# A change to a kernel

A Trainium2 kernel in raw Bass. Each change is traced through the code before it is run; then its result is given, and at the end why.

## The inputs

From the reference program:

~~~python
D_MODEL = 1024
BATCH = 1
SEQ = 256
DEPTH = 2
DEC_BATCH = 8
DEC_SEQ = 8
PAST_LEN = 256
PAGE_SIZE = 128
MIX_W = D_MODEL // 2
HG_DK = 128
HG_HEADS = MIX_W // HG_DK
HG_DV = MIX_W // HG_HEADS
HG_CHUNK = 64
NSA_HD = 64
NSA_HEADS = MIX_W // NSA_HD
NSA_KV_HEADS = 2
NSA_GROUP = NSA_HEADS // NSA_KV_HEADS
KV_W = NSA_KV_HEADS * NSA_HD
CMP_BLOCK = 32
CMP_STRIDE = 16
SLC_BLOCK = 64
TOP_N = 16
WINDOW = 512
WIN_QBLOCK = 128
SLC_QBLOCK = 64
ROPE_THETA = 500000.0
ROPE_DIM = NSA_HD // 4
D_FF = ((8 * D_MODEL // 3) + 127) // 128 * 128
CONV_W = 3
N_BRANCH = 2
NORM_EPS = 1e-6
NEG_INF = -1e30
LB_FLOOR = 1e-30
FORCE_SCORE = 1e9
IN_SIZES = (MIX_W, MIX_W, MIX_W, MIX_W, MIX_W, KV_W, KV_W, KV_W, KV_W, KV_W, KV_W, 3 * NSA_HEADS, N_BRANCH * D_MODEL)
kernel_name = 'hgrn2_nsa_convffn_hybrid_step'
~~~

The reference program's inputs, by name, type and shape:

~~~text
x_prompt: float32 [1, 256, 1024]
x_sample: float32 [8, 8, 1024]
cache_cmp_kv: float32 [2, 20, 128, 2, 2, 64]
cache_slc_kv: float32 [2, 20, 128, 2, 2, 64]
cache_win_kv: float32 [2, 8, 256, 2, 2, 64]
state_hgrn: float32 [2, 8, 4, 128, 128]
state_conv: float32 [2, 8, 2, 2816]
page_table: int32 [8, 2]
norm_mix: float32 [2, 1024]
w_in: float32 [2, 1024, 5400]
hg_lower: float32 [2, 512]
hg_norm: float32 [2, 128]
cmp_pe: float32 [2, 2, 32, 64]
cmp_w1: float32 [2, 2, 32, 64, 64]
cmp_w2: float32 [2, 2, 64, 64]
w_branch: float32 [2, 2, 512, 1024]
w_out: float32 [2, 1024, 1024]
norm_ffn: float32 [2, 1024]
w_gate_up: float32 [2, 1024, 5632]
conv_w: float32 [2, 3, 2816]
conv_b: float32 [2, 2816]
w_down: float32 [2, 2816, 1024]
norm_final: float32 [1024]
~~~

## The kernel

This version passes the check below. Parts that the changes do not touch are left out, as marked.

~~~python
from contextlib import ExitStack
import concourse.bass as bass
from concourse import mybir
F32 = mybir.dt.float32
F32R = mybir.dt.float32r
I32 = mybir.dt.int32
ALU = mybir.AluOpType
ACT = mybir.ActivationFunctionType
AX = mybir.AxisListType
P = 128
D, DEPTH, SEQ, NSEQ, STEPS, PAST = 1024, 2, 256, 8, 8, 256
PAGE, NPAGE, POOLN = 128, 2, 20
MIX, HH, HD = 512, 4, 128
NH, KVH, GRP, ND = 8, 2, 4, 64
KD = D // P
SMP = NSEQ * STEPS
T = SEQ + SMP
# ... lines 18 to 20 left out
NCB = 15
# ... lines 22 to 25 left out
SCALE = ND ** -0.5
C_HQ, C_HF, C_HI, C_HG, C_NQ, C_KC, C_KS, C_GT, C_MG = 0, 512, 1024, 1536, 2048, 2560, 2816, 3328, 3352
TM = [P, P, SMP]
# ... lines 29 to 32 left out
DOWN = [[6, 6, 6, 4], [6, 8, 8]]
# ... lines 34 to 48 left out
LAST_USE = {"par": "cst", "w_kvc": "kvc2", "w_kvn": "kvn2", "w_nq": "nq3", "w_hf": "hf3",
# ... lines 50 to 55 left out
SPLIT = [(_b, _a, KD) for _b in BY_HEAD for _a in range(2)]
# ... lines 57 to 66 left out
SPLIT += [(f"ff{j // JPB}", j % JPB, KD) for j in range(NJ)]
DNU = len(SPLIT)
for _mh in range(2):
    for _n, _kn in enumerate(DOWN[_mh]):
# ... lines 71 to 81 stand in the diff
    out += [(f"wo{m}", "V") for m in range(KD)]
    for j in range(NJ):
        out += [(f"g{j}", "V"), (f"u{j}", "V")]
    return out + [(f"dn0_{m}", "V") for m in range(4)]
# ... lines 86 to 124 left out
    def __init__(self, plan, banks, full, emptied, before=None):
        self.no = {name: n for n, (name, _) in enumerate(plan)}
        self.plan, self.banks, self.full, self.emptied, self.before = plan, banks, full, emptied, before
# ... lines 128 to 147 left out
        self.eng, self.count, self.last = eng, {}, None
    def up(self, sem):
        self.count[sem.name] = self.count.get(sem.name, 0) + 1
        self.last = (sem, self.count[sem.name])
        return sem, 1
# ... lines 153 to 163 left out
def hybrid_step(nc, x_prompt, x_sample, cache_cmp, cache_slc, cache_win, state_hgrn, state_conv, page_table, norm_mix,
# ... lines 165 to 168 left out
    with ctx:
        def sb(name, cols, dt=F32):
            return ctx.enter_context(nc.sbuf_tensor(name, [P, cols], dt))
        def sem(name):
            return ctx.enter_context(nc.semaphore(name))
# ... lines 174 to 179 left out
        mixb_at = (nc.sbuf_base + 31) // 32 * 32
        mixb = sb("mixb", 14592)
        attb_at = (nc.sbuf_base + 31) // 32 * 32
        attb = sb("attb", 4608)
        work_at = (nc.sbuf_base + 31) // 32 * 32
# ... lines 185 to 191 left out
        stok = work[:, 4744:6280].rearrange("p (i c) -> p i c", i=3)
# ... lines 193 to 203 left out
        rs = work[:, 7936:7936 + T]
# ... lines 205 to 211 left out
        rsc = sb("rsc", 8)
# ... lines 213 to 215 left out
        def con(name, rows=P):
            a, b = CONST[name]
            return cst_all[0:rows, a:b]
        ident, ones = con("ident"), con("ones")
# ... lines 220 to 228 left out
        vH = part(mixb, 7680, 3 * MIX).rearrange("p (i c) -> p i c", i=3)
# ... lines 230 to 240 left out
        sq = part(mixb, 0, KD * T).rearrange("p (k t) -> p k t", k=KD)
        ring_r = nc.alloc_sbuf_tensor_at("ring_low", [P, NSLOT * SLOT], F32R, offset=ring_at)
        work_r = nc.alloc_sbuf_tensor_at("work_parts", [P, 7936], F32R, offset=work_at)
        oN_low = part(work_r, 0, 4 * T).rearrange("p (m t) -> p m t", m=4)
        m_low = nc.alloc_sbuf_tensor_at("merged_low", [P, KD * T], F32R, offset=attb_at)[:, :].rearrange(
            "p (k t) -> p k t", k=KD)
        act_r = nc.alloc_sbuf_tensor_at("act_parts", [P, 2 * NJ * T], F32R, offset=mixb_at)
        h_low = nc.alloc_sbuf_tensor_at("h_low", [P, KD * T], F32R, offset=hT_at)[:, :].rearrange(
            "p (k t) -> p k t", k=KD)
        h_high = part(work_r, 1280 + 2 * UNIT_COLS, KD * T).rearrange("p (k t) -> p k t", k=KD)
        oH_low, oH_high, oN_high = (part(act_r, at, 4 * T).rearrange("p (m t) -> p m t", m=4)
# ... lines 252 to 257 stand in the diff
        def cmp_rows(s):
            return cmpT[:, :, :, s, :].rearrange("p j x n -> p x n j")
        def cmp_bank(bank):
            return bank[:, :].rearrange("p (x n j) -> p x n j", x=4, j=8)
# ... lines 262 to 264 left out
        probs = [part(*at, 4 * 512).rearrange("p (r w k) -> p r w k", r=GRP, w=2) for at in ((attb, 0), (mixb, 11520))]
        probT = part(attb, 2048, 4 * 512).rearrange("p (x c) -> p x c", x=4)
        probTc = part(attb, 4096, 512)
        sprobs = [part(*at, 512).rearrange("p (w k) -> p w k", w=2) for at in ((attb, 1280), (work, 1280))]
        snews = [part(*at, 2 * SMP).rearrange("p (w k) -> p w k", w=2) for at in ((attb, 1792), (work, 1792))]
        sprobTs = [part(*at, 512).rearrange("p (x c) -> p x c", x=4) for at in ((attb, 1920), (work, 1920))]
# ... lines 271 to 290 left out
        def unit_high(u):
            b, _, n = SPLIT[u]
            at = 1280 + UNIT_COLS * (u % 2)
# ... lines 294 to 299 left out
        landed = [sem(f"ring_landed{s}") for s in range(NSLOT)]
        pro_full, pro_x, lb_in, lb_exp = sem("pro_full"), sem("pro_x"), sem("lower_in"), sem("lower_exp")
        xin_in, y_stored = sem("x_in"), sem("y_stored")
        end_full, end_act, end_dve = sem("end_full"), sem("end_emptied_by_act"), sem("end_emptied_by_dve")
        end_h, end_sq, end_ax, end_rs_act = sem("end_h"), sem("end_squares"), sem("end_ax"), sem("end_rs_act")
        end_ax_act, end_ax_dve = sem("end_ax_emptied_by_act"), sem("end_ax_emptied_by_dve")
        end_rs_ready, eps_ready = sem("end_rs_ready"), sem("eps_ready")
        spare, half_read, zeros_ready = sem("spare"), sem("first_half_read"), sem("zeros_ready")
        first_consts_in, consts_in, copied = sem("first_consts_in"), sem("consts_in"), sem("window_copied")
        def lsem(name):
            return [sem(f"{name}_{l}") for l in range(DEPTH)]
        state_stored = [lsem("state_stored0"), lsem("state_stored1")]
        down_read, kv_stored, m_hi = lsem("down_unit_read"), lsem("keys_and_values_stored"), lsem("merged_high")
        m_lo, w_high, w_low = lsem("merged_low_ready"), lsem("weights_high"), lsem("weights_low")
        h_hi, h_lo, stored = lsem("h_high"), lsem("h_low_ready"), lsem("outputs_stored")
        mm_full, mm_act, mm_dve = lsem("mm_full"), lsem("mm_emptied_by_act"), lsem("mm_emptied_by_dve")
        ax_full, ax_act, ax_dve = lsem("ax_full"), lsem("ax_emptied_by_act"), lsem("ax_emptied_by_dve")
        squares, rs_ready, h_ready = lsem("squares"), lsem("rs_ready"), lsem("h_ready")
        entry_hi, entry_lo = lsem("entry_high"), lsem("entry_low")
        x_ready, squares_x = lsem("x_ready"), lsem("squares_of_new_x")
        k_roped, rows_ready = lsem("k_roped"), lsem("compressor_rows_ready")
        q_ready, hid_ready, sig_ready = lsem("q_ready"), lsem("hidden_ready"), lsem("sigmoid_ready")
        mul_ready, ql_ready, kl_ready = lsem("hgrn_inputs_ready"), lsem("q_level_ready"), lsem("k_level_ready")
# ... lines 323 to 328 stand in the diff
        cvo_ready = lsem("cvo_ready")
        on_hi, oh_hi, on_ready = sem("on_high"), sem("oh_high"), sem("on_parts_ready")
        dve_step, act_step, pool_step = sem("dve_step"), sem("act_step"), sem("pool_step")
        squares_added, prm_ready = sem("first_squares_added"), sem("params_ready")
# ... lines 333 to 338 stand in the diff
        for l in range(DEPTH):
            MM.append(Banks(MM_PLAN, mmb, mm_full[l], {"A": mm_act[l], "V": mm_dve[l]}, MM[-1] if l else None))
            AXR.append(Banks(AX_PLAN, axb, ax_full[l], {"A": ax_act[l], "V": ax_dve[l]}, AXR[-1] if l else PRO))
# ... lines 342 to 347 left out
        down_units = [u for u, (b, _, _) in enumerate(SPLIT) if b[:2] == "dn"]
# ... lines 349 to 371 left out
        def _(sp):
# ... lines 373 to 380 left out
            def load(b, lay):
# ... lines 382 to 442 left out
                elif b.startswith("dn"):
                    mh, n = int(b[2]), int(b[4:])
                    k0, kn = sum(DOWN[mh][:n]), DOWN[mh][n]
# ... lines 446 to 509 left out
            def layer(lay):
                nonlocal L
                L = lay
                for n, b in enumerate(BLOCKS):
                    stores_before(b, lay)
                    if n + NSLOT < NBLK or lay + 1 < DEPTH:
                        if b == "cmp":
                            sp.wait_ge(rows_ready[L], NSEQ)
                        elif b in LAST_USE:
                            R = MM[L] if LAST_USE[b] in MM[L].no else AXR[L]
                            sp.wait_ge(*R.filled(LAST_USE[b]))
# ... lines 521 to 532 left out
            sp.dma_start(y_s.rearrange("b s c -> (b s) c"), yout[0:SMP, 2, :]).then_inc(y_stored, 16)
# ... lines 534 to 539 left out
        def _(pe):
            L = 0
            def begin(R, name):
                w = R.vacant(name)
                if w:
                    pe.wait_ge(*w)
                return R.bank(name)
            def mm(out, lhsT, rhs, start, stop):
                return nc.tensor.matmul(out, lhsT, rhs, start=start, stop=stop)
            def tr(out, in_):
                return nc.tensor.transpose(out, in_, ident[0:in_.shape[0], 0:in_.shape[0]])
            def params_turned(l):
                pe.wait_ge(*landed_at("par", l))
                s = slot("par")
                bank = begin(MM[l], "par")
                tr(bank[:, 0:105], s[0:105, 0:P])
                tr(bank[:, P:P + 32], s[0:32, P:2 * P]).then_inc(mm_full[l], 1)
# ... lines 557 to 567 stand in the diff
                w = kt_of("w_kvc", KD, 280)
                bank = begin(MM[L], f"kvc{i}")
                for k in range(KD):
                    if i == 0:
                        pe.wait_ge(h_ready[L], k + 1)
                    if i < 2:
                        last = mm(bank[:, 0:256], hT[:, k, i:SEQ:2], w[:, k, 0:256], k == 0, k == KD - 1)
                    else:
                        for g in range(2):
                            last = mm(bank[SMP * g:SMP * g + SMP, 0:140], hT[:, k, SEQ:T], w[:, k, 140 * g:140 * g + 140],
                                      k == 0, k == KD - 1)
                for k in range(KD if i < 2 else 0):
                    last = mm(bank[0:TM[i], 256:280], hT[:, k, P * i:P * i + TM[i]], w[:, k, 256:280], k == 0,
# ... lines 581 to 588 left out
            def end_sums(tiles):
                bank = begin(END_AX, "sums") if tiles[0] == 0 else END_AX.bank("sums")
                for k in tiles:
                    pe.wait_ge(end_sq, k + 1)
                    for i in (0, 2, 1):
                        last = mm(bank[0:TM[i], i:i + 1], sq[:, k, P * i:P * i + TM[i]], ones[:, 0:1], k == 0 and i == 0,
# ... lines 595 to 597 left out
            def turned_back(half, tiles):
                for i in range(3):
                    n = 3 * half + i
                    R = end_ring(n)
                    bank = begin(R, f"y{n}") if tiles[0] == 4 * half else R.bank(f"y{n}")
                    for k in tiles:
                        pe.wait_ge(end_h, k + 1)
                        last = tr(bank[0:TM[i], P * (k % 4):P * (k % 4) + P], hT[:, k, P * i:P * i + TM[i]])
                    if tiles[-1] == 4 * half + 3:
                        last.then_inc(R.full, 1)
# ... lines 608 to 628 stand in the diff
            def plain(w, c0):
                return lambda v, k: v[:, k, c0:c0 + P]
            def column_states():
                s = slot("par")
# ... lines 633 to 635 left out
                last.then_inc(ax_full[L], 1)
            def rows_turned(q):
                name = f"cc{q}" if q < NSEQ else "cp"
                bank = begin(AXR[L], name)
                pe.wait_ge(rows_ready[L], q + 1)
                for x in range(4):
                    last = tr(bank[:, P * x:P * x + P], craw[:, q, P * x:P * x + P])
# ... lines 643 to 648 stand in the diff
                high = part(work_r, 1280 + UNIT_COLS * (u % 2), UNIT_COLS).rearrange("p (k c) -> p k c", k=4)
                for i in range(3):
                    bank = begin(MM[L], f"{name}{i}") if half == 0 else MM[L].bank(f"{name}{i}")
# ... lines 652 to 659 stand in the diff
                    last.then_inc(half_read, 1)
# ... lines 661 to 672 stand in the diff
                split_tile(MM[L], f"nq{m}", u, m % 2, h_high, h_low)
            def out_gate(h, l):
                if h == 0:
                    pe.wait_ge(*landed_at("w_hg", l))
                w = kt_of("w_hg", KD, 512)
                feature_tile(f"hg{h}", w, plain(w, P * h))
            def split_gate(m, y):
                u = MGU + (m - 4 if m < 6 else m - 2)
                pe.wait_ge(w_low[L], u + 1)
                split_tile(MM[L], f"mg{'ab'[y]}{m}", u, y, h_high, h_low)
# ... lines 683 to 685 left out
            def inner_part(bank, c, h):
                rows = slice(64 * (c % 2), 64 * (c % 2) + 64)
                return mm(bank[rows, P * h:P * h + P], acc[rows, c // 2, h, :], vH[rows, c // 2, P * h:P * h + P], h == 0,
                          c == 0 and h == HH - 1)
            def state_part(bank, c, h):
                rows = slice(64 * (c % 2), 64 * (c % 2) + 64)
                return mm(bank[rows, P * h:P * h + P], qL[:, h, S1 * c:S1 * c + S1], sP[:, c - 1, h, :], False,
                          h == HH - 1)
            def prompt_outputs():
# ... lines 695 to 704 left out
                last.then_inc(ax_full[L], 1)
                for h in range(HH):
                    last = state_part(banks[1], 3, h)
                last.then_inc(ax_full[L], 1)
            def sample_outputs(l):
                for y in range(2):
                    bank = begin(AXR[L], f"os{y}")
                    for h in range(HH):
# ... lines 713 to 715 left out
                        for j in range(4):
                            at = h * T + SEQ + STEPS * (4 * y + j)
                            mm(bank[32 * j:32 * j + 32, P * h:P * h + P], qL_flat[:, at:at + 32], s0[:, h % 2, 4 * y + j, :],
                               h == 0, False)
                    for h in range(HH):
                        for j in range(4):
                            at = STEPS * (4 * y + j)
                            last = mm(bank[32 * j:32 * j + STEPS, P * h:P * h + P], acc[0:SMP, 2, h, at:at + STEPS],
                                      vH[0:SMP, 2, P * h:P * h + P], False, h == HH - 1)
                    last.then_inc(ax_full[L], 1)
            def state_deltas(h):
                pe.wait_ge(vx_ready[L], h + 1)
                for y in range(2):
                    bank = begin(AXR[L], f"ds{'ab'[y]}{h}")
                    rows = slice(32 * y, 32 * y + 32)
# ... lines 731 to 750 left out
            def level(kk):
# ... lines 752 to 758 left out
                for h in range(HH):
                    for c in range(4):
                        at = (c // 2) * 256 + h * S1
# ... lines 762 to 806 left out
            def values(n):
# ... lines 808 to 821 left out
                last.then_inc(ax_full[L], 1)
            def sample_scores(n, hb, g):
# ... lines 824 to 829 left out
                last.then_inc(ax_full[L], 1)
# ... lines 831 to 837 left out
                last.then_inc(ax_full[L], 1)
            def sample_turned(n):
# ... lines 840 to 844 left out
                last.then_inc(ax_full[L], 1)
# ... lines 846 to 848 left out
                tr(bank[0:NCB, 2 * P:3 * P], pcb[n % 2][:, 0:NCB]).then_inc(ax_full[L], 1)
            def sample_values(n, hb, g):
# ... lines 851 to 856 left out
                for w in range(2):
                    mm(out, snewT[0:SMP, w, :], stok[0:SMP, 2, 256 * w + P + 64 * g:256 * w + P + 64 * g + 64], w == 0,
# ... lines 859 to 866 left out
                last.then_inc(ax_full[L], 1)
            def sample_rows_turned(hb):
                bank = begin(AXR[L], f"ovt{hb}")
                pe.wait_ge(*AXR[L].emptied_at(f"ov{5 + 2 * hb}"))
                tr(bank[:, 0:P], orow[:, :]).then_inc(ax_full[L], 1)
            def layer(l):
                nonlocal L
# ... lines 874 to 882 stand in the diff
                        row_scales()
                if l == 0:
                    pe.wait_ge(consts_in, 32)
# ... lines 886 to 894 left out
                token_rows("hi", HIU, 0)
                level(3)
                token_rows("hi", HIU, 1)
# ... lines 898 to 906 left out
                for m in range(4):
                    bank = begin(AXR[L], f"nqr{m}")
                    pe.wait_ge(*MM[L].emptied_at(f"nq{m}"))
                    mm(bank[:, 0:T], con("perm"), qraw[:, m, :], True, True).then_inc(ax_full[L], 1)
                for x in range(2):
# ... lines 912 to 916 left out
                    last.then_inc(ax_full[L], 1)
# ... lines 918 to 929 left out
                for j in range(16):
                    for v in range(2):
                        rows = cmpT[:, j % 8, 2 * v:2 * v + 2, :, j // 8:j // 8 + NCB].rearrange(
                            "p g s n -> p (g s) n")
                        last = mm(banks[v][64 * v:64 * v + 64, 0:2 * NCS * NCB], w1[:, v, j, :], rows, j == 0, j == 15)
                        if j == 15:
                            last.then_inc(ax_full[L], 1)
# ... lines 937 to 988 left out
                for hb in range(2):
# ... lines 990 to 1002 left out
                    for c in (2 * hb, 2 * hb + 1):
# ... lines 1004 to 1007 left out
                        rows = slice(64 * (c % 2), 64 * (c % 2) + 64)
# ... lines 1009 to 1064 left out
                for u in down_units:
                    b, a, kn = SPLIT[u]
                    mh, n = int(b[2]), int(b[4:])
                    R = (MM[L], AXR[L])[mh]
# ... lines 1069 to 1080 left out
                    tiles = [(k0 + kk, m) for kk in range(kn) for m in range(4)]
# ... lines 1082 to 1120 left out
        def _(sc):
            L = 0
            def A(out, in_, f, **kw):
                return nc.scalar.activation(out, in_, f, **kw)
            st = Steps(sc)
            def norm(st, bank):
                sc.wait_ge(*bank[1])
                A(rs[:, 0:T], bank[0][:, 0:T], ACT.Ln, bias=epsb[:, 0:1], scale=1.0 / D).then_inc(*st.up(ax_act[L]))
                sc.wait_ge(*st.settled())
                A(rs[:, 0:T], rs[:, 0:T], ACT.Exp, scale=-0.5).then_inc(*st.up(rs_ready[L]))
            def square_of_x(l, k, sem):
                if l:
                    sc.wait_ge(down_read[l - 1], 1 + max(n for n, u in enumerate(down_inner) if SPLIT[u][0] == "dn1_1"))
                sc.wait_ge(*x_tile(l, k))
                A(sq[:, k, :], xT[:, k, :], ACT.Square).then_inc(sem, 1)
            def entry_high(l, k):
                sc.wait_ge(*x_tile(l, k))
                sc.wait_ge(prm_ready, l + 1)
                A(h_high[:, k, :], xT[:, k, :], ACT.Copy, scale=prm[:, k:k + 1]).then_inc(*st.up(entry_hi[l]))
            def split(u, l):
# ... lines 1141 to 1147 left out
                A(unit_high(u), unit_of(u, ring), ACT.Copy).then_inc(*st.up(w_high[l]))
            def layer(l):
# ... lines 1150 to 1152 left out
                def take(R, name):
                    sc.wait_ge(*R.filled(name))
                    return R.bank(name)
# ... lines 1156 to 1159 left out
                for h in range(HH):
                    sc.wait_ge(*MM[L].emptied_at(f"hf{h}"))
                    A(kH[:, h, :], pH[:, h, :], ACT.Sigmoid, scale=-1.0)
# ... lines 1163 to 1170 left out
                def pair_rows(q, src):
                    A(craw[:, q, :].rearrange("p (x a d) -> p x a d", x=4, a=2),
                      src.rearrange("p a (x d) -> p x a d", x=4), ACT.Copy).then_inc(*st.up(rows_ready[L]))
                sc.wait_ge(*landed_at("cmp", l))
                sc.sem_inc(spare, 1)
                for q in range(NSEQ):
                    pair_rows(q, slot("cmp").rearrange("p (s a c) -> p s a c", s=NSEQ, a=2)[:, q])
# ... lines 1178 to 1183 stand in the diff
                        A(cmp_rows(q), cmp_bank(bank), ACT.Copy).then_inc(*st.up(ax_act[L]))
                cached_rows(range(4))
                split(HIU + 1, l)
                split(KVU, l)
# ... lines 1188 to 1201 stand in the diff
                    if i < 2:
                        A(gts[:, i, :], bank[:, 256:280], ACT.Sigmoid)
                        A(ctok[:, i, :], bank[:, 0:256], ACT.Copy).then_inc(*st.up(mm_act[L]))
                    else:
                        A(gts[0:SMP, i, :], bank[SMP:P, 116:140], ACT.Sigmoid)
                        A(ctok[0:SMP, i, 140:256], bank[SMP:P, 0:116], ACT.Copy)
                        A(ctok[0:SMP, i, 0:140], bank[0:SMP, 0:140], ACT.Copy).then_inc(*st.up(mm_act[L]))
                    if i == 1:
# ... lines 1210 to 1212 left out
                        A(ktn[:, 0, :], bank[:, 0:T], ACT.Copy).then_inc(*st.up(ax_act[L]))
                        bank = take(AXR[L], "cp")
                        A(cmp_rows(NSEQ), cmp_bank(bank), ACT.Copy).then_inc(*st.up(ax_act[L]))
                take(AXR[L], "hidk")
                bank = take(AXR[L], "hidv")
                for v, name in enumerate(("hidk", "hidv")):
                    rows = slice(64 * v, 64 * v + 64)
                    A(hbias[rows, 0:1], AB(name)[rows, 300:301], ACT.Copy).then_inc(*st.up(act_step))
                sc.wait_ge(*st.settled())
                for v, name in enumerate(("hidk", "hidv")):
                    rows = slice(64 * v, 64 * v + 64)
                    A(hid[rows].rearrange("p g s n -> p (g s n)"), AB(name)[rows, 0:2 * NCS * NCB],
                      ACT.Gelu_apprx_tanh, bias=hbias[rows, 0:1]).then_inc(*st.up(hid_ready[L]))
# ... lines 1226 to 1231 left out
                def merge_gate(m, y):
# ... lines 1233 to 1235 left out
                    A(mgs[:, m % MGB, :] if y else merged[:, m, :], bank[:, 0:T], ACT.Sigmoid).then_inc(*st.up(mm_act[L]))
# ... lines 1237 to 1240 left out
                A(kraw.rearrange("p s n -> p (s n)"), bank[:, 0:NCS * NCB], ACT.Copy).then_inc(*st.up(kraw_ready))
                sc.wait_ge(*st.settled())
                sc.sem_inc(*st.up(ax_act[L]))
                for n in range(3):
                    bank = take(AXR[L], f"vc{n}")
                    A(vc[0:NCB, 3 * n:3 * n + 3].rearrange("p s g d -> p (s g d)"), bank[0:NCB, 0:6 * ND],
                      ACT.Copy).then_inc(*st.up(ax_act[L]))
                sc.wait_ge(ql_ready[L], len(LEVELS) + 1)
                for h in (0, 2):
                    bank = take(AXR[L], f"krt{h}")
                    A(krP[:, h].rearrange("p i d -> p (i d)"), bank[:, 0:256], ACT.Copy)
                    A(krS[0:SMP, h, :], bank[0:SMP, 256:384], ACT.Copy).then_inc(*st.up(ax_act[L]))
                def turned(n):
                    for x in range(0, 2 * (UNITS[n][0] + 1), 2):
                        bank = take(AXR[L], f"tp{n}_{x}")
                        A(probT[:, x, :], bank[:, :], ACT.Copy).then_inc(*st.up(ax_act[L]))
                    bank = take(AXR[L], f"tpc{n}")
                    A(probTc[0:NCB, :], bank[0:NCB, :], ACT.Copy).then_inc(*st.up(ax_act[L]))
                def unit_exp(n):
# ... lines 1260 to 1263 left out
                    for e in range(4):
                        for w in range(2):
                            c = 4 * (w + 1) + e
                            last = A(prob[:, e, w, 0:nk], prob[:, e, w, 0:nk], ACT.Exp, bias=nm[:, c:c + 1],
                                     scale=SCALE, accum_out=sm[:, c:c + 1])
# ... lines 1269 to 1412 left out
            for n in range(0, 6, 2):
                R = end_ring(n)
                sc.wait_ge(*R.filled(f"y{n}"))
                half, i = n // 3, n % 3
                A(yout[0:TM[i], i, 512 * half:512 * half + 512], R.bank(f"y{n}")[0:TM[i], :], ACT.Copy,
                  scale=rsc[0:TM[i], i:i + 1]).then_inc(R.emptied["A"], 1)
        @block.vector
        def _(ve):
# ... lines 1421 to 1446 left out
            V.tensor_copy(pro[:, :], PRO.bank("low")[:, 0:16]).then_inc(pro_x, 1)
# ... lines 1448 to 1471 left out
            def layer(l):
# ... lines 1473 to 1477 left out
                def take(R, name):
                    ve.wait_ge(*R.filled(name))
                    return R.bank(name)
# ... lines 1481 to 1555 left out
                def unit_reduce(n):
# ... lines 1557 to 1561 left out
                    for e in range(4):
# ... lines 1563 to 1567 left out
                        last.then_inc(*st.up(ax_dve[L]))
# ... lines 1569 to 1581 left out
                def unit_turned(n):
                    i, rp = UNITS[n]
                    for x in range(1, 2 * (i + 1), 2):
                        bank = take(AXR[L], f"tp{n}_{x}")
                        V.tensor_copy(probT[:, x, :], bank[:, :]).then_inc(*st.up(ax_dve[L]))
                def unit_out(n):
                    i, rp = UNITS[n]
                    bank = take(AXR[L], f"ov{n}")
                    V.tensor_copy(oN[:, 2 * rp:2 * rp + 2, P * i:P * i + P],
                                  bank[:, 0:256].rearrange("p (r q) -> p r q", r=2)).then_inc(*st.up(ax_dve[L]))
# ... lines 1592 to 1602 left out
                def forget_in(h):
                    bank = take(MM[L], f"hf{h}")
                    V.tensor_tensor(pH[:, h, :], bank[:, 0:T], rs[:, 0:T], ALU.mult).then_inc(*st.up(mm_dve[L]))
                def forget(h):
                    ve.wait_ge(sig_ready[L], h + 1)
                    V.tensor_scalar(pH[:, h, :], pH[:, h, :], lbl[:, 4 + h:5 + h], lbl[:, h:h + 1], ALU.mult, ALU.add)
                    V.tensor_scalar(kH[:, h, :], kH[:, h, :], lbl[:, 4 + h:5 + h], None, ALU.mult).then_inc(
                        *st.up(mul_ready[L]))
                def query_in(h):
                    bank = take(MM[L], f"hq{h}")
                    V.tensor_tensor(qH[:, h, :], bank[:, 0:T], rs[:, 0:T], ALU.mult).then_inc(*st.up(mm_dve[L]))
                def query(h):
                    ve.wait_ge(sig_ready[L], HH + h + 1)
                    V.scalar_tensor_tensor(qH[:, h, :], qH[:, h, :], HD ** -0.5, sgq[:, h, :], ALU.mult,
                                           ALU.mult).then_inc(*st.up(mul_ready[L]))
# ... lines 1618 to 1623 stand in the diff
                        forget(h - 1)
                    if h % 2:
                        split(2 + h // 2, l)
                for h in range(HH):
# ... lines 1628 to 1635 stand in the diff
                        query(h - 1)
                    if h == 1:
                        split(4, l)
                query(HH - 1)
# ... lines 1640 to 1642 left out
                for kk in range(len(LEVELS)):
                    if kk > 1:
                        level_q(kk)
                    if kk < 2:
                        raw_query(kk)
                    if kk == 2:
                        raw_query(2)
                        split(HIU, l)
# ... lines 1651 to 1656 stand in the diff
                            V.scalar_tensor_tensor(hT[:, k, :], xT[:, k, :], prm[:, k:k + 1], rs[:, 0:T], ALU.mult,
# ... lines 1658 to 1663 stand in the diff
                ve.sem_inc(*st.up(ql_ready[L]))
                for m in range(4):
                    bank = take(AXR[L], f"nqr{m}")
                    V.tensor_tensor(qT[:, m, :], bank[:, 0:T], con("sinq"), ALU.mult).then_inc(*st.up(ax_dve[L]))
                bank = take(AXR[L], "kt1")
                V.tensor_copy(ktn[:, 1, :], bank[:, 0:T]).then_inc(*st.up(ax_dve[L]))
                for m in range(4):
                    link(V.tensor_tensor(qraw[:, m, :], qraw[:, m, :], con("cosq"), ALU.mult))
                    V.tensor_tensor(qT[:, m, :], qT[:, m, :], qraw[:, m, :], ALU.add).then_inc(*st.up(q_ready[L]))
# ... lines 1673 to 1675 left out
                V.tensor_tensor(kt1, rot, con("scmp").unsqueeze(1).to_broadcast([P, NCS, NCB]), ALU.mult).then_inc(
                    *st.up(ax_dve[L]))
                link(V.tensor_tensor(kt2, kraw, con("ccmp").unsqueeze(1).to_broadcast([P, NCS, NCB]), ALU.mult))
                V.tensor_tensor(kcT[:, :, :], kt1, kt2, ALU.add).then_inc(*st.up(kc_ready))
                for h in (1, 3):
                    bank = take(AXR[L], f"krt{h}")
                    V.tensor_copy(krP[:, h].rearrange("p i d -> p (i d)"), bank[:, 0:256])
                    V.tensor_copy(krS[0:SMP, h, :], bank[0:SMP, 256:384]).then_inc(*st.up(ax_dve[L]))
# ... lines 1684 to 1703 left out
                def sample_rows_out(hb):
                    bank = take(AXR[L], f"ovt{hb}")
                    t0 = SEQ + 4 * STEPS * hb
                    V.tensor_copy(oN[:, :, t0:t0 + 4 * STEPS].rearrange("p r (b s) -> p b r s", b=4),
                                  bank[:, 0:P].rearrange("p (b r s) -> p b r s", b=4, r=GRP)).then_inc(*st.up(ax_dve[L]))
                for hb in range(2):
                    for x in (1, 3) if hb else ():
                        bank = take(AXR[L], f"skt{hb}_{x}")
                        V.tensor_copy(kvT[:, x // 2, 2 * (x % 2):2 * (x % 2) + 2, :].rearrange("p b t -> p (b t)"),
                                      bank[:, :]).then_inc(*st.up(ax_dve[L]))
# ... lines 1714 to 1774 left out
                def low(out, in_, high, sem):
# ... lines 1776 to 1899 left out
                for u in range(DNU + 2, len(SPLIT)):
                    if u == DNU + 3:
                        for n in range(6):
# ... lines 1903 to 1906 left out
                            ve.sem_inc(*st.up(ax_dve[L]))
                    split(u, l)
                    if u == DNU + 10:
                        for m in range(4):
                            bank = take(MM[L], f"dn0_{m}")
                            V.tensor_tensor(xT[:, m, :], xT[:, m, :], bank[:, 0:T], ALU.add).then_inc(*st.up(x_ready[L]))
                        ve.wait_ge(*st.settled())
                        for m in range(4):
                            ve.sem_inc(*st.up(mm_dve[L]))
# ... lines 1916 to 1918 left out
                for k in range(KD + 1):
                    if 4 <= k < KD:
                        bank = take(AXR[L], f"dn1_{k - 4}")
                        V.tensor_tensor(xT[:, k, :], xT[:, k, :], bank[:, 0:T], ALU.add).then_inc(*st.up(x_ready[L]))
# ... lines 1923 to 1928 left out
                    if 4 <= k < KD:
                        ve.wait_ge(*x_tile(nxt, k))
                        ve.sem_inc(*st.up(ax_dve[L]))
# ... lines 1932 to 1938 left out
            for n in range(1, 6, 2):
                R = end_ring(n)
                ve.wait_ge(*R.filled(f"y{n}"))
                half, i = n // 3, n % 3
                V.tensor_scalar(yout[0:TM[i], i, 512 * half:512 * half + 512], R.bank(f"y{n}")[0:TM[i], :],
                                rsc[0:TM[i], i:i + 1], None, ALU.mult).then_inc(R.emptied["V"], 1)
        @block.gpsimd
        def _(po):
            G = nc.gpsimd
            L = 0
            st = Steps(po)
            def layer(l):
                nonlocal L
                L = l
                def link(ins):
# ... lines 1954 to 1963 stand in the diff
                if l == 0:
# ... lines 1965 to 1970 stand in the diff
                    m = LEVELS[kk]
                    if m == 1:
                        po.sem_inc(*st.up(kl_ready[L]))
                    else:
                        if m > 2:
                            po.wait_ge(*AXR[L].filled(f"lvs{kk - 1}" if LEVELS[kk - 1] < STEPS else f"lv{kk - 1}"))
                        ts = T if m < STEPS else SEQ
                        G.tensor_tensor(kL[:, :, 0:ts], kH[:, :, 0:ts], rH[:, :, 0:ts], ALU.mult).then_inc(
                            *st.up(kl_ready[L]))
                    po.wait_ge(*st.settled())
                    if kk > 1:
                        po.wait_ge(p_done[L], kk - 1)
                    if m < STEPS:
                        r = rH[:, :, :].rearrange("p h t -> p (h t)").rearrange("p (n u m) -> p n u m", u=2, m=m)
                        p_ = pH[:, :, :].rearrange("p h t -> p (h t)").rearrange("p (n u m) -> p n u m", u=2, m=m)
                        link(G.tensor_tensor(r[:, :, 0, :], r[:, :, 0, :],
# ... lines 1987 to 1994 left out
                    po.sem_inc(*st.up(r_done[L]))
                for i in range(3):
                    n = TM[i]
                    po.wait_ge(*MM[L].emptied_at(f"kvn{i}"))
# ... lines 1999 to 2009 left out
                    po.sem_inc(*st.up(k_roped[L]))
                po.wait_ge(*AXR[L].filled(f"lv{len(LEVELS) - 1}"))
                G.tensor_tensor(kL[:, :, :], kH[:, :, :], rH[:, :, :], ALU.mult).then_inc(*st.up(kl_ready[L]))
                po.wait_ge(*st.settled())
                po.sem_inc(*st.up(r_done[L]))
                po.sem_inc(*st.up(r_done[L]))
                po.wait_ge(q_ready[L], 4)
# ... lines 2017 to 2019 left out
                po.wait_ge(*MM[L].emptied_at("hi2"))
                def values_by_sequence(h):
                    if h >= 2:
                        po.wait_ge(*AXR[L].filled(f"dsb{h - 2}"))
# ... lines 2024 to 2145 left out
~~~

## The check

Each version is built for the chip and then run in the instruction-level simulator with its race detector on. The run must end, and the outputs must be finite and agree with the reference within bounds. A version can fail by a data race, a semaphore race, a deadlock, NaN or inf, wrong values, a read of memory that it has not written, or a refusal by the build. The simulator fills memory that was never written with NaN and refuses most reads of bytes that still belong to an earlier tile.

## Change 1, to the kernel above

~~~diff
--- before.py
+++ after.py
@@ -71,11 +71,11 @@
         SPLIT += [(f"dn{_mh}_{_n}", 0, (_kn + 1) // 2), (f"dn{_mh}_{_n}", (_kn + 1) // 2, _kn // 2)]
 UNIT_COLS = 2048
 GATES = [[(1, 0), (1, 1), (2, 0)], [(2, 1), (3, 0), (3, 1)]]
-NADD = 6
 UNITS = [(i, rp) for i in range(2) for rp in range(GRP // 2)]
 def mm_plan():
     out = [("par", "V")] + [(f"hf{h}", "V") for h in range(HH)] + [(f"hq{h}", "V") for h in range(HH)]
-    out += [(f"nq{m}", "V") for m in range(4)] + [(f"{x}{i}", "A") for x in ("hi", "kvn", "kvc") for i in range(3)]
+    out += [(f"nq{m}", "V") for m in range(4)]
+    out += [(f"{x}{i}", "V" if i == 2 and x != "kvc" else "A") for x in ("hi", "kvn", "kvc") for i in range(3)]
     out += [(f"hg{h}", "V") for h in range(HH)]
     for m in range(KD):
         out += [(f"mga{m}", "A"), (f"mgb{m}", "A")]
@@ -252,6 +252,10 @@
                                     for at in (0, 5120, 6400))
         m_high = part(act_r, 2560, KD * T).rearrange("p (k t) -> p k t", k=KD)
         act_high, act_low = (part(act_r, NJ * T * n, NJ * T).rearrange("p (j t) -> p j t", j=NJ) for n in range(2))
+        row_parts = [nc.alloc_sbuf_tensor_at(f"row_parts{n}", [P, P * kn], F32R, offset=at)[:, :].rearrange(
+            "p (k x t) -> p k x t", k=kn, x=2) for n, (kn, at) in enumerate(((6, work_at + 4 * 8256), (2, attb_at + 4 * 4320)))]
+        def sample_parts(k):
+            return row_parts[k // 6][:, k % 6].rearrange("p x t -> p (x t)")
         xin = part(mixb, 4096, 3 * D).rearrange("p (i c) -> p i c", i=3)
         yout = part(mixb, 4096, 3 * D).rearrange("p (i c) -> p i c", i=3)
         cmpT = attb[:, :].rearrange("p (j x s n) -> p j x s n", j=8, x=4, s=NCS)
@@ -323,6 +327,7 @@
         r_done, p_done, max_ready = lsem("r_updated"), lsem("p_updated"), lsem("max_ready")
         exp_ready, scaled, vx_ready = lsem("exp_ready"), lsem("probs_scaled"), lsem("vx_ready")
         s_ready, sn_ready, sqo_ready = lsem("state_ready"), lsem("new_state"), lsem("o_squares")
+        high_rows = lsem("sample_rows_of_high_parts")
         decayed, merged_ready, pre_ready = lsem("state_decayed"), lsem("merged_ready"), lsem("prefix_ready")
         conv_ready, gelu_ready, act_ready = lsem("conv_ready"), lsem("gelu_ready"), lsem("act_ready")
         biased, gated_up, act_hi = lsem("conv_centre"), lsem("act_product"), lsem("act_high")
@@ -333,6 +338,7 @@
         qs_ready, kraw_ready, kc_ready = sem("q_sample_ready"), sem("kcmp_raw_ready"), sem("kcmp_ready")
         cmax_ready, cexp_ready, cscaled = sem("compressed_max"), sem("compressed_exp"), sem("compressed_scaled")
         oh_ready, sums_ready, rso_ready = sem("oh_parts_ready"), sem("o_square_sums"), sem("o_rs")
+        row_parts_ready = sem("sample_row_parts_ready")
         oh_raw, glast_ready = sem("oh_raw"), sem("glast_ready")
         PRO = Banks(PRO_PLAN, axb, pro_full, {"V": pro_x})
         MM, AXR = [], []
@@ -557,11 +563,7 @@
             def norm1_sums():
                 bank = begin(AXR[L], "norm1")
                 pe.wait_ge(squares_added, 2 * L + 1)
-                mm(bank[:, 0:T], ones, sq[:, NADD - 1, :], True, False)
-                for k in range(NADD, KD):
-                    pe.wait_ge(squares[L], k + 1)
-                    last = mm(bank[:, 0:T], ones, sq[:, k, :], False, k == KD - 1)
-                last.then_inc(ax_full[L], 1)
+                mm(bank[:, 0:T], ones, sq[:, KD - 1, :], True, True).then_inc(ax_full[L], 1)
             def compressed_rows(i, l):
                 if i == 0:
                     pe.wait_ge(*landed_at("w_kvc", l))
@@ -608,21 +610,19 @@
             def square_sums():
                 bank = begin(AXR[L], "norm2")
                 pe.wait_ge(squares_added, 2 * L + 2)
-                mm(bank[:, 0:T], ones, sq[:, NADD - 1, :], True, False)
-                for k in range(NADD, KD):
-                    pe.wait_ge(squares_x[L], k + 1)
-                    last = mm(bank[:, 0:T], ones, sq[:, k, :], False, k == KD - 1)
-                last.then_inc(ax_full[L], 1)
+                mm(bank[:, 0:T], ones, sq[:, KD - 1, :], True, True).then_inc(ax_full[L], 1)
             def split_products(out, high, low, x_high, x_low, start, stop):
                 mm(out, high, x_high, start, False)
                 mm(out, high, x_low, False, False)
                 return mm(out, low, x_high, False, stop)
-            def split_tile(R, name, u, h, x_high, x_low, tile_ready=None):
+            def split_tile(R, name, u, h, x_high, x_low, tile_ready=None, between=None):
                 bank = begin(R, name)
                 kn = SPLIT[u][2]
                 for k in range(kn):
                     if tile_ready is not None:
                         pe.wait_ge(tile_ready[0], tile_ready[1] + k + 1)
+                    if between is not None and k == kn // 2:
+                        between()
                     last = split_products(bank[:, 0:T], unit_high(u)[:, k, h, :], unit_of(u, ring_r)[:, k, h, :],
                                           x_high[:, k, :], x_low[:, k, :], k == 0, k == kn - 1)
                 last.then_inc(R.full, 1)
@@ -643,6 +643,7 @@
                 last.then_inc(ax_full[L], 1)
             def token_rows(name, u0, half):
                 u = u0 + half
+                pe.wait_ge(row_parts_ready, L + 1)
                 pe.wait_ge(w_low[L], u + 1)
                 at = (BNO[SPLIT[u][0]] % NSLOT) * SLOT + UNIT_COLS * half
                 low = part(ring_r, at, UNIT_COLS).rearrange("p (k c) -> p k c", k=4)
@@ -652,8 +653,12 @@
                     rows = slice(P * i, P * i + TM[i])
                     for kk in range(4):
                         k = 4 * half + kk
-                        last = split_products(bank[0:TM[i], :], h_high[:, k, rows], h_low[:, k, rows], high[:, kk, :],
-                                              low[:, kk, :], k == 0, k == KD - 1)
+                        if i < 2:
+                            last = split_products(bank[:, :], h_high[:, k, rows], h_low[:, k, rows], high[:, kk, :],
+                                                  low[:, kk, :], k == 0, k == KD - 1)
+                        else:
+                            mm(bank[:, :], sample_parts(k), high[:, kk, :], k == 0, False)
+                            last = mm(bank[:, :], sample_parts(k), low[:, kk, :], False, k == KD - 1)
                     if half:
                         last.then_inc(mm_full[L], 1)
                 if half == 0:
@@ -661,12 +666,14 @@
             def row_scales():
                 bank = begin(AXR[L], "rst")
                 pe.wait_ge(rs_ready[L], 1)
-                for i in range(3):
-                    last = mm(bank[0:TM[i], i:i + 1], rs[:, P * i:P * i + TM[i]], ident[:, 0:1], True, True)
+                for i in range(2):
+                    mm(bank[:, i:i + 1], rs[:, P * i:P * i + P], ident[:, 0:1], True, True)
+                for y in range(2):
+                    last = mm(bank[SMP * y:SMP * y + SMP, 2:3], rs[:, SEQ:T], ident[:, 0:1], True, True)
                 last.then_inc(ax_full[L], 1)
-            def entry_tile(name, u, h, tile_ready=None):
+            def entry_tile(name, u, h, tile_ready=None, between=None):
                 pe.wait_ge(w_low[L], u + 1)
-                split_tile(MM[L], name, u, h, h_high, h_low, tile_ready)
+                split_tile(MM[L], name, u, h, h_high, h_low, tile_ready, between)
             def queries(m):
                 u = 4 + m // 2
                 pe.wait_ge(w_low[L], u + 1)
@@ -874,9 +881,8 @@
                 L = l
                 column_states()
                 entry_tile("hf0", 0, 0, (entry_lo[L], 0))
-                norm1_sums()
                 for h in range(1, HH):
-                    entry_tile(f"hf{h}", h // 2, h % 2)
+                    entry_tile(f"hf{h}", h // 2, h % 2, None, norm1_sums if h == 1 else None)
                 for h in range(HH):
                     entry_tile(f"hq{h}", 2 + h // 2, h % 2)
                     if h == 0:
@@ -1178,6 +1184,8 @@
                 split(HIU, l)
                 if l:
                     sc.wait_ge(stored[l - 1], 16 * 3)
+                def sample_rows_high(out, bank):
+                    A(out, bank[SMP:P, :], ACT.Copy, scale=rsc[SMP:P, 6:7]).then_inc(*st.up(high_rows[L]))
                 def cached_rows(tiles):
                     for q in tiles:
                         bank = take(AXR[L], f"cc{q}")
@@ -1188,14 +1196,18 @@
                 sc.wait_ge(*AXR[L].emptied_at("rst"))
                 for i in range(3):
                     bank = take(MM[L], f"hi{i}")
-                    A(vH[0:TM[i], i, :], bank[0:TM[i], :], ACT.Copy, scale=rsc[0:TM[i], 4 + i:5 + i]).then_inc(
-                        *st.up(mm_act[L]))
+                    if i < 2:
+                        A(vH[:, i, :], bank[:, :], ACT.Copy, scale=rsc[:, 4 + i:5 + i]).then_inc(*st.up(mm_act[L]))
+                    else:
+                        sample_rows_high(vH[0:SMP, 2, :], bank)
                 split(KVU + 1, l)
                 take(MM[L], "kvn2")
                 for i in range(3):
                     bank = take(MM[L], f"kvn{i}")
-                    A(stok[0:TM[i], i, :], bank[0:TM[i], :], ACT.Copy, scale=rsc[0:TM[i], 4 + i:5 + i]).then_inc(
-                        *st.up(mm_act[L]))
+                    if i < 2:
+                        A(stok[:, i, :], bank[:, :], ACT.Copy, scale=rsc[:, 4 + i:5 + i]).then_inc(*st.up(mm_act[L]))
+                    else:
+                        sample_rows_high(stok[0:SMP, 2, :], bank)
                 cached_rows(range(4, NSEQ))
                 for i in range(3):
                     bank = take(MM[L], f"kvc{i}")
@@ -1618,6 +1630,11 @@
                 def raw_query(m):
                     bank = take(MM[L], f"nq{m}")
                     V.tensor_tensor(qraw[:, m, :], bank[:, 0:T], rs[:, 0:T], ALU.mult).then_inc(*st.up(mm_dve[L]))
+                def sample_rows(name, n, out):
+                    bank = take(MM[L], f"{name}2")
+                    ve.wait_ge(high_rows[L], n)
+                    V.scalar_tensor_tensor(out, bank[0:SMP, :], rsc[0:SMP, 6:7], out, ALU.mult, ALU.add).then_inc(
+                        *st.up(mm_dve[L]))
                 for h in range(HH):
                     forget_in(h)
                     if h:
@@ -1628,8 +1645,7 @@
                     query_in(h)
                     if h == 1:
                         bank = take(AXR[L], "rst")
-                        V.tensor_copy(rsc[:, 4:6], bank[:, 0:2])
-                        V.tensor_copy(rsc[0:SMP, 6:7], bank[0:SMP, 2:3]).then_inc(*st.up(ax_dve[L]))
+                        V.tensor_copy(rsc[:, 4:7], bank[:, 0:3]).then_inc(*st.up(ax_dve[L]))
                     if h == 0:
                         forget(HH - 1)
                     else:
@@ -1651,6 +1667,8 @@
                         raw_query(3)
                     if 3 <= kk < 6:
                         split(HIU + kk - 2, l)
+                    if kk == 5:
+                        sample_rows("hi", 1, vH[0:SMP, 2, :])
                     if kk == 6:
                         ve.wait_ge(*MM[L].filled("kvn2"))
                         for k in range(KD):
@@ -1658,6 +1676,7 @@
                                                    ALU.mult).then_inc(*st.up(h_ready[L]))
                             if k == 1:
                                 level_take(kk)
+                        sample_rows("kvn", 2, stok[0:SMP, 2, :])
                     else:
                         level_take(kk)
                 link(V.tensor_tensor(qL[:, :, :], qH[:, :, :], pH[:, :, :], ALU.mult))
@@ -1954,10 +1973,10 @@
                     ins.then_inc(*st.up(pool_step))
                     po.wait_ge(*st.settled())
                 def squares_up_to_added(ready):
-                    for m in range(1, NADD):
+                    for m in range(1, KD):
                         po.wait_ge(ready, m + 1)
                         last = G.tensor_tensor(sq[:, m, :], sq[:, m - 1, :], sq[:, m, :], ALU.add)
-                        if m + 1 < NADD:
+                        if m + 1 < KD:
                             link(last)
                     last.then_inc(squares_added, 1)
                 squares_up_to_added(squares[L])
@@ -1965,6 +1984,11 @@
                     po.wait_ge(consts_in, 32)
                 po.wait_ge(*AXR[L].filled("norm1"))
                 link(G.memset(rH[:, :, :], 1.0))
+                po.wait_ge(entry_lo[L], KD)
+                for n, tiles in enumerate((slice(0, 6), slice(6, KD))):
+                    for x, src in enumerate((h_high, h_low)):
+                        last = G.tensor_copy(row_parts[n][:, :, x, :], src[:, tiles, SEQ:T])
+                last.then_inc(*st.up(row_parts_ready))
                 po.wait_ge(mul_ready[L], 2 * HH)
                 po.sem_inc(*st.up(kl_ready[L]))
                 for kk in range(1, len(LEVELS)):
~~~

### Trace

1. The diff, hunk by hunk.
- `NADD` goes. In `mm_plan`, `hi2` and `kvn2` become banks emptied by "V".
- New F32R tensors `row_parts`: 6·128 columns at `work_at + 4 * 8256`, and 2·128 columns at `attb_at + 4 * 4320`.
- New semaphores: `high_rows` per layer, and one `row_parts_ready`.
- `norm1_sums` and `square_sums` become one matmul on `sq[:, KD - 1, :]`. Pool adds all eight tiles.
- `split_tile` gains `between`, and `norm1_sums` moves into the middle of `hf1`.
- `token_rows` waits for `row_parts_ready`; for i == 2 it uses a 128-wide stationary operand.
- `row_scales` writes sample scales to both partition halves, and `rsc[:, 4:7]` is copied whole.
- ACT scales bank rows 64..127, and DVE adds rows 0..63 scaled.
- Pool copies sample columns of `h_high` and `h_low` into `row_parts`.

2. Sums. Pool runs m = 1..7: `sq[:, m]` = `sq[:, m-1]` + `sq[:, m]`, each after `ready` m+1. The chain links up to m = 6, and m = 7 increments `squares_added`. Tile 7 then holds all eight squares. The matmul waits for `2 * L + 1` or `2 * L + 2`, and Pool raises it once per sum. This closes.

3. `between` in `hf1`. Does the matmul into the norm1 bank disturb the open `hf1` group? It runs at k == 4 into an AX bank, while `hf1` is in an MM bank. The Trainium skill's PSUM page confines `first_mm` to the bank and quadrants written, so the partial sum stands. DVE's `forget_in(0)` needs `rs`, hence norm1, and PE reaches it with nothing from DVE's later work. No cycle is visible.

4. Emptying counts. The plan's "V" order is par, hf0..3, hq0..3, nq0..3, hi2, kvn2, hg. DVE empties nq0..nq2 at kk 0..2, nq3 before kk 4, hi2 at kk 5 and kvn2 at kk 6. The orders agree. ACT increments mm_act for hi0, hi1, kvn0, kvn1, then kvc0..2, which also agrees.

5. Could DVE at kk 5 wait for ever? `sample_rows("hi", 1, ...)` needs hi2 filled and `high_rows` 1. PE needs the low half of HIU+1, made at kk 3. ACT reaches `sample_rows_high` after `split(KVU, l)`, which needs PE's first-half reads and the landed `w_kvn` weights. At kk 6, `high_rows` 2 comes on ACT before `cached_rows(range(4, NSEQ))`. Both waits are met.

6. PSUM sharing. For hi2, ACT reads rows 64..127 and DVE reads 0..63 after `high_rows`, which is raised on ACT's completion. Matmul output is 128 rows by 512 columns, one bank. Stationary `sample_parts(k)` is x-major, 64 high then 64 low, so rows 0..63 give the high products and 64..127 the low ones. `rsc[SMP:P, 6:7]` gets its values from the second y trip of `row_scales`. Four `start=True` groups share bank columns 0..2, but they accumulate nothing, so a cleared bit does no harm.

7. Pool's waits and operands. `po.wait_ge(entry_lo[L], KD)` matches PE's hf0 wait up to 8. Copies are SBUF to SBUF, legal on Pool. `row_parts_ready` rises once per layer, and PE waits for L+1. The fourth copy carries the increment, and each Q7 core runs its share in order.

8. Addresses of part 0. `rs` ends at 7936 + 320 = 8256 and part 0 covers work 8256..9023. What else lives there is left out, so this part cannot be judged.

9. Addresses of part 1. It covers attb columns 4320..4575, inside 4608. Who else owns them at that time? `cmpT = attb[:, :].rearrange("p (j x s n) -> p j x s n", j=8, x=4, s=NCS)` takes all of attb. `cmp_bank` gives n = 512/(4·8) = 16, so s = 4608/(8·4·16) = 9. Column = 576j + 144x + 16s + n. 4320 = 576·7 + 144·2, so part 1 covers j = 7, x = 2 for every s, and x = 3 for s = 0..6.

10. Is cmpT live then? ACT runs `cached_rows(range(4))` before `split(HIU + 1, l)`. For q = 0..3 it writes 4320..4383 (j 7, x 2) and 4464..4527 (j 7, x 3). In part 1's order k, x, t, 4320..4383 is all of k = 6 high, and 4464..4527 is most of k = 7 high with the start of k = 7 low. PE reads k = 6, 7 in `token_rows("hi", HIU, 1)`, which needs HIU+1's weights and so follows those ACT writes. One of the two tenants must lose its data: row parts become compressor rows, or cmpT rows become sample parts. Later `cached_rows(range(4, NSEQ))` does not restore s = 0..3.

11. Is Pool's write ordered with ACT's? Pool's copy waits for norm1 filled and `entry_lo`, neither raised after `cached_rows`. ACT's write waits only for `cc{q}` filled. Since hi half 1 needs `cached_rows`, and the three lines hi 0, `level(3)`, hi 1 show no transposes, the `cc` transposes seem to stand in the left-out lines before `token_rows("hi", HIU, 0)`, hence before PE's `row_parts_ready` wait. That wait therefore does not order them. An earlier `level` on PE, waiting on Pool's `kl_ready`, could; its place relative to the transposes is left out.

12. The overlap in attb is certain from the printed layout. Without an earlier level, ACT's and Pool's writes to the same bytes are unordered and the race detector meets that first. With one, they are ordered and the sample values come out wrong. No printed wait orders the pair, so a data race is forecast, with wrong values as the close alternative.

Verdict before the run: it fails with a data race (chance of passing: 5 in 100).

### Result

The version read memory that it had not written, or went out of bounds.

~~~text
RuntimeError: Attempt to read data for sbuf tensor row_parts1_55 (id: 41) accessed memory that's potentially conflicting with
  - attb (line 171, 
~~~

## Trying a fix

Steps 9 and 10 found this fault. `row_parts1_55` is part 1, placed at `attb_at + 4 * 4320` inside `attb`, which `cmpT` fills; the message is cut after line 171. A repair has to give tiles 6 and 7 storage that no other tenant writes.

~~~diff
--- before.py
+++ after.py
@@ -253,8 +253,8 @@
         m_high = part(act_r, 2560, KD * T).rearrange("p (k t) -> p k t", k=KD)
         act_high, act_low = (part(act_r, NJ * T * n, NJ * T).rearrange("p (j t) -> p j t", j=NJ) for n in range(2))
-        row_parts = [nc.alloc_sbuf_tensor_at(f"row_parts{n}", [P, P * kn], F32R, offset=at)[:, :].rearrange(
-            "p (k x t) -> p k x t", k=kn, x=2) for n, (kn, at) in enumerate(((6, work_at + 4 * 8256), (2, attb_at + 4 * 4320)))]
+        row_parts = nc.alloc_sbuf_tensor_at("row_parts", [P, P * 6], F32R, offset=work_at + 4 * 8256)[:, :].rearrange(
+            "p (k x t) -> p k x t", k=6, x=2)
         def sample_parts(k):
-            return row_parts[k // 6][:, k % 6].rearrange("p x t -> p (x t)")
+            return row_parts[:, k].rearrange("p x t -> p (x t)")
         xin = part(mixb, 4096, 3 * D).rearrange("p (i c) -> p i c", i=3)
         yout = part(mixb, 4096, 3 * D).rearrange("p (i c) -> p i c", i=3)
@@ -652,12 +652,12 @@
                     bank = begin(MM[L], f"{name}{i}") if half == 0 else MM[L].bank(f"{name}{i}")
                     rows = slice(P * i, P * i + TM[i])
-                    for kk in range(4):
+                    for kk in ((2, 3, 0, 1) if half and i == 2 else range(4)):
                         k = 4 * half + kk
-                        if i < 2:
-                            last = split_products(bank[:, :], h_high[:, k, rows], h_low[:, k, rows], high[:, kk, :],
-                                                  low[:, kk, :], k == 0, k == KD - 1)
+                        if i < 2 or k >= 6:
+                            last = split_products(bank[0:TM[i], :], h_high[:, k, rows], h_low[:, k, rows], high[:, kk, :],
+                                                  low[:, kk, :], k == 0, i < 2 and k == KD - 1)
                         else:
                             mm(bank[:, :], sample_parts(k), high[:, kk, :], k == 0, False)
-                            last = mm(bank[:, :], sample_parts(k), low[:, kk, :], False, k == KD - 1)
+                            last = mm(bank[:, :], sample_parts(k), low[:, kk, :], False, k == 5)
                     if half:
                         last.then_inc(mm_full[L], 1)
@@ -1986,7 +1986,6 @@
                 link(G.memset(rH[:, :, :], 1.0))
                 po.wait_ge(entry_lo[L], KD)
-                for n, tiles in enumerate((slice(0, 6), slice(6, KD))):
-                    for x, src in enumerate((h_high, h_low)):
-                        last = G.tensor_copy(row_parts[n][:, :, x, :], src[:, tiles, SEQ:T])
+                for x, src in enumerate((h_high, h_low)):
+                    last = G.tensor_copy(row_parts[:, :, x, :], src[:, 0:6, SEQ:T])
                 last.then_inc(*st.up(row_parts_ready))
                 po.wait_ge(mul_ready[L], 2 * HH)
~~~

Nothing of the row parts lies in `attb` any more. Tiles 6 and 7 are read from `h_high` and `h_low`, which the prompt tiles read in the same call, and all their products go to rows 0..63, which are summed with rows 64..127 anyway. Tiles 4 and 5 come last, so the closing matmul covers 128 rows. The new risk is the mixed row count within one group; the old one is a hidden tenant of columns 8256..9023 of `work`. Chance of passing: 77 in 100.

The patched version passed the check.

The run confirms that tiles 6 and 7 can be read from `h_high` and `h_low` directly; it was not made on a chip. This cures the overlap but gives up the 128-wide operand for two of eight sample tiles. "storage that no other tenant writes" asks too much: `hT` later overwrites `h_low`, after `kvn2` is filled. Columns s 4..8 of `cmpT`, which ACT writes only after `kvn2`, may offer another place if no left-out tenant uses them.

## Why change 1 failed

The deciding rule is the check's own: most reads of bytes that still belong to an earlier tile are refused, this one among them. The layout comes from the code. Before the change, `token_rows` read every sample tile from `h_high` and `h_low`, so `attb` held none of its operands. By the code a chip would be harmed too: the matmul would multiply compressor rows, or the compressor rows would be lost. Not run.

The trace in hindsight. Steps 9 and 10 found the real fault, and their column numbers recount correctly. Step 12 went wrong in turning it into a verdict: "ACT's and Pool's writes to the same bytes are unordered and the race detector meets that first", and, if ordered, "the sample values come out wrong".

The ordered branch ignored the check's statement that the simulator "refuses most reads of bytes that still belong to an earlier tile". The second row part has its own `alloc_sbuf_tensor_at` name, while `cmpT` is a view of `attb`, so ordering the writes would lead to a refused read, not to finite wrong values.

Step 10 already placed ACT's writes before PE's read through `split(HIU + 1, l)`; step 12 should have followed that to the read. The run reached the refused read after both writes and reported no race between them, so they were ordered here.

Step 8 left part 0 unjudged. The patched version keeps that address and passed, so no second fault showed there.

To carry over. When a change lays a new named tensor over an existing buffer, map its columns into every view of that buffer, and check whether a write under either name falls between a write under the other and the read that needs it: the simulator refuses most such reads, and here it refused the new tensor's.
